# A change to a kernel

A Trainium2 kernel in raw Bass. Each change is traced through the code before it is run; then its result is given, and at the end why.

## The inputs

From the reference program:

~~~python
D_MODEL = 1024
BATCH = 1
SEQ = 512
DEPTH = 1
D_LRU = 1024
LRU_HEADS = 16
LRU_HEAD_DIM = D_LRU // LRU_HEADS
CONV_WIDTH = 4
LRU_C = 8.0
D_POOL = 512
POOL_WINDOWS = (2, 4, 8, 16)
POOL_GROUPS = len(POOL_WINDOWS)
POOL_GROUP_DIM = D_POOL // POOL_GROUPS
D_IN = 2 * D_LRU + D_POOL + 2 * D_MODEL
N_GROUPS = 4
EXPERTS_PER_GROUP = 8
N_EXPERTS = N_GROUPS * EXPERTS_PER_GROUP
TOP_K_EXPERT = 2
D_EXPERT = 512
EXPERT_BLOCK = 256
PLE_DIM = 256
EPS = 1e-6
kernel_name = "hybrid_rglru_pool_hmoe_ple"
_drawn_inputs = setup_inputs
def setup_inputs(seed: int = 0) -> dict:
    key = jax.random.key(seed)
    ks = jax.random.split(key, 32)
    L, D = DEPTH, D_MODEL
    nrm = lambda k, shape, scale: jax.random.normal(k, shape, jnp.float32) * scale
    a_lo, a_hi = 0.9 ** (1.0 / LRU_C), 0.999 ** (1.0 / LRU_C)
    a0 = jax.random.uniform(ks[9], (L, D_LRU), jnp.float32, a_lo, a_hi)
    return {
        "x": nrm(ks[0], (BATCH, SEQ, D), 1.0),
        "p": nrm(ks[1], (DEPTH, BATCH, SEQ, PLE_DIM), 1.0),
        "norm_mix_g": 1.0 + nrm(ks[2], (L, D), 0.05),
        "w_in": nrm(ks[3], (L, D, D_IN), D ** -0.5),
        "conv_w": nrm(ks[4], (L, CONV_WIDTH, D_LRU), CONV_WIDTH ** -0.5),
        "conv_b": nrm(ks[5], (L, D_LRU), 0.02),
        "w_rg": nrm(ks[6], (L, LRU_HEADS, LRU_HEAD_DIM, LRU_HEAD_DIM), LRU_HEAD_DIM ** -0.5),
        "b_rg": nrm(ks[7], (L, D_LRU), 0.02),
        "w_ig": nrm(ks[8], (L, LRU_HEADS, LRU_HEAD_DIM, LRU_HEAD_DIM), LRU_HEAD_DIM ** -0.5),
        "b_ig": nrm(ks[10], (L, D_LRU), 0.02),
        "lru_lambda": jnp.log(a0) - jnp.log1p(-a0),
        "w_pool": nrm(ks[11], (L, POOL_GROUPS, POOL_GROUP_DIM, POOL_GROUP_DIM), POOL_GROUP_DIM ** -0.5),
        "pool_scale": 1.0 + nrm(ks[12], (L, D_POOL), 0.05),
        "w_up_a": nrm(ks[13], (L, D_LRU, D), D_LRU ** -0.5),
        "w_up_b": nrm(ks[14], (L, D_POOL, D), D_POOL ** -0.5),
        "w_out": nrm(ks[15], (L, D, D), D ** -0.5),
        "norm_ffn_g": 1.0 + nrm(ks[16], (L, D), 0.05),
        "w_router_group": nrm(ks[17], (L, D, N_GROUPS), D ** -0.5),
        "b_router_group": nrm(ks[18], (L, N_GROUPS), 0.01),
        "w_router_expert": nrm(ks[19], (L, D, N_EXPERTS), D ** -0.5),
        "b_router_expert": nrm(ks[20], (L, N_EXPERTS), 0.01),
        "w_gate_e": nrm(ks[21], (L, N_EXPERTS, D, D_EXPERT), D ** -0.5),
        "w_up_e": nrm(ks[22], (L, N_EXPERTS, D, D_EXPERT), D ** -0.5),
        "w_down_e": nrm(ks[23], (L, N_EXPERTS, D_EXPERT, D), D_EXPERT ** -0.5),
        "norm_ple_g": 1.0 + nrm(ks[24], (L, D), 0.05),
        "w_ple": nrm(ks[25], (L, PLE_DIM, D), PLE_DIM ** -0.5),
        "w_ple_gate": nrm(ks[26], (L, D, D), D ** -0.5),
        "final_norm_g": 1.0 + nrm(ks[27], (D,), 0.05),
    }
def setup_inputs(seed=0):
    import zlib
    import numpy as np
    out = dict(_drawn_inputs(seed))
    spreads = {}
    factors = {'b_rg': 23.68,
     'b_ig': 17.827,
     'b_router_group': 3.137,
     'b_router_expert': 3.835,
     'norm_ple_g': 6.846}
    for name, (base, spread) in spreads.items():
        noise = np.random.default_rng([zlib.crc32(name.encode()), seed]).standard_normal(out[name].shape)
        drawn = base * np.exp(spread * noise) if base else spread * noise
        out[name] = __import__('jax').numpy.asarray(drawn.astype(out[name].dtype))
    for name, factor in factors.items():
        out[name] = (out[name] * factor).astype(out[name].dtype)
    return out
~~~

## The kernel

This version passes the check below. Parts that the changes do not touch are left out, as marked.

~~~python
from contextlib import ExitStack
import concourse.bass as bass
from concourse import mybir
ALU = mybir.AluOpType
ACT = mybir.ActivationFunctionType
AX = mybir.AxisListType
F32 = mybir.dt.float32
F32R = mybir.dt.float32r
BF16 = mybir.dt.bfloat16
I32 = mybir.dt.int32
U32 = mybir.dt.uint32
P = 128
# ... lines 13 to 15 left out
GELU_CUBIC = 0.044715
GELU_SCALE = 1.5957691216057308
# ... lines 18 to 24 stand in the diff
          w_gate_e, w_up_e, w_down_e, norm_ple_g, w_ple, w_ple_gate, final_norm_g, out):
    _, S, D = x.shape
    TT = S // P
    KD = D // P
# ... lines 29 to 31 left out
    NE = b_router_expert.shape[1]
    PG = NE // NG
    FE = w_gate_e.shape[3]
    KF = FE // P
    KP = p.shape[3] // P
# ... lines 37 to 43 stand in the diff
    blocks += [("out", 0, KD), ("out", TT, KD)]
    FIRST_MERGE = 5
    FIRST_OUT = len(blocks) - 2
    halves = [(n, h) for n, (_, _, kt) in enumerate(blocks) for h in range(kt // 4)]
# ... lines 48 to 55 left out
    y_rows = nc.dram_tensor("expert_rows", [2 * S, D], F32, kind="Internal").ap()
    y_halves = y_rows.rearrange("r (h d) -> (r h) d", h=2)
    ctx = ExitStack()
    with ctx:
        def sb(name, shape, dt=F32):
            return ctx.enter_context(nc.sbuf_tensor(name, shape, dt))
        def sem(name):
            return ctx.enter_context(nc.semaphore(name))
        def sb_twin(name, words):
            offset = -(-nc.sbuf_base // 32) * 32
            return sb(name, [P, words]), [
                nc.alloc_sbuf_tensor_at(f"{name}_rounded{w // SLOT}", [P, min(SLOT, words - w)], F32R, offset=offset + 4 * w)
                for w in range(0, words, SLOT)]
# ... lines 69 to 71 left out
        ring = ring_words[:, :].rearrange("p (s w) -> p s w", s=SLOTS)
        r1, (r1_r,) = sb_twin("r1", KD * S)
        r2, (r2_r,) = sb_twin("r2", KD * S)
        r3, (r3_r,) = sb_twin("r3", KD * S)
        r4, (r4_r,) = sb_twin("r4", NB * W)
        gain = sb("gain", [P, D])
        junk = sb("junk", [P, D])
# ... lines 79 to 81 left out
        u2 = r2[:, :].rearrange("p (i d) -> p i d", i=TT)
# ... lines 83 to 112 left out
        def gate_a(j):
            return (junk, gain)[j % 4 // 2][:, (j % 2) * S:(j % 2 + 1) * S]
# ... lines 115 to 132 stand in the diff
        tap = lambda j, c: prm[:, j * NX + c:j * NX + c + 1]
        col = lambda row, c: prm[:, row * NX + c:row * NX + c + 1]
# ... lines 135 to 137 left out
        ident = sb("ident", [P, P])
        before = sb("before", [P, P], BF16)
        ones = sb("ones", [P, P], BF16)
        iota = sb("iota", [P, C])
        token = sb("token", [P, TT])
# ... lines 143 to 153 left out
        el = sb("el", [P, TT, NE])
        cand = sb("cand", [P, TT, NE])
        oh1 = sb("oh1", [P, TT, NE])
# ... lines 157 to 168 stand in the diff
        small_in = sem("small_in")
        lru_in = sem("lru_in")
        gain_in = sem("gain_in")
        slot_full = [sem(f"slot_full{s}") for s in range(SLOTS)]
# ... lines 173 to 182 left out
        norm_done = sem("norm_done")
        dve_chain = sem("dve_chain")
        act_chain = sem("act_chain")
        ut_psum = sem("ut_psum")
# ... lines 187 to 228 left out
        eexp_ready = sem("eexp_ready")
        routed_ready = sem("routed_ready")
# ... lines 231 to 241 stand in the diff
        gate_up_psum = sem("gate_up_psum")
        sig_ready = sem("sig_ready")
        gated = sem("gated")
        hidden_ready = sem("hidden_ready")
        hT_psum = sem("hT_psum")
        hT_ready = sem("hT_ready")
        y_psum = sem("y_psum")
        y_stored = sem("y_stored")
        rows_taken = sem("rows_taken")
        scattered = [sem(f"scattered{b}") for b in range(4)]
        row_free = sem("row_free")
# ... lines 253 to 267 left out
        def slots_at(m):
            return 16 * (m // SLOTS + 1)
        bank_read = {"xa": conv_done, "xb": xb_copied, "ya": ya_used, "ga": gate_a_ready, "ua": up_a_used,
                     "gb": gate_b_ready, "ub": up_b_used, "out": h1_ready}
        def split_high(act, n, h):
            act.wait_ge(half_in[n % 2][h], 16 * sum(1 for m, g in halves if m <= n and m % 2 == n % 2 and g == h))
            nc.scalar.activation(high_half(n, h), whole_half(n, h), ACT.Copy).then_inc(high_ready, 1)
        def split_low(eng, api, n, h):
            eng.wait_ge(high_ready, halves.index((n, h)) + 1)
            api.tensor_tensor(low_half(n, h), whole_half(n, h), high_half(n, h),
                              ALU.subtract).then_inc(low_ready[low_engine[n, h]], 1)
        gate_steps = ((0, slice(0, KD)), (1, slice(0, KD // 2)), (1, slice(KD // 2, KD)))
        def gate_low(eng, api, step):
            h, ks = gate_steps[step]
# ... lines 282 to 287 stand in the diff
        def wslot(n, k):
            return ring[:, n % SLOTS, :].rearrange("p (k f) -> p k f", k=k)
        T_PLE = 0
        T_PG = T_PLE + 1
        s0 = T_PLE % SLOTS
        wple = ring[:, s0, 0:KP * D].rearrange("p (k n) -> p k n", k=KP)
        p_rows = ring[:, s0, KP * D:KP * D + TT * KP * P].rearrange("p (i n) -> p i n", i=TT)
# ... lines 295 to 304 left out
        def gate_part(kind, h):
            of = {"whole": ring[:, T_PG + h, :], "low": slot_r[T_PG + h][:, :], "high": slot_r[T_PG + 2 + h][:, :]}[kind]
# ... lines 307 to 309 left out
        def _(sp):
# ... lines 311 to 314 left out
            def small_loads():
# ... lines 316 to 327 left out
                sp.dma_start(wrt[:, :, 0:NG], w_router_group[0].rearrange("(p k) n -> p k n", p=P)).then_inc(lru_in, 16)
                sp.dma_start(wrt[:, :, NG:NL], w_router_expert[0].rearrange("(p k) n -> p k n", p=P)).then_inc(lru_in, 16)
                sp.dma_start(brt[:, 0:NG], b_router_group[0].partition_broadcast(P)).then_inc(lru_in, 16)
                sp.dma_start(brt[:, NG:NL], b_router_expert[0].partition_broadcast(P)).then_inc(lru_in, 16)
            for n, h in halves:
# ... lines 333 to 335 left out
                if n >= 2:
                    sp.wait_ge(tile_done, 4 * (n - 1))
                w, col0 = {"xa": (w_in, 0), "ya": (w_in, 1024), "xb": (w_in, 2048), "ga": (w_in, 2560), "gb": (w_in, 3584),
                           "ua": (w_up_a, 0), "ub": (w_up_b, 0), "out": (w_out, 0)}[kind]
                sp.dma_start(whole_half(n, h), dense(w, 4 * h, col0 + first * P)).then_inc(half_in[n % 2][h], 16)
# ... lines 341 to 391 stand in the diff
                sp.wait_ge(final_ready, q + 1)
                sp.dma_start(out[0, i * P:(i + 1) * P, part], u3[:, i, part]).then_inc(stored, 16)
            sp.wait_ge(stored, 16 * 2 * TT)
        @block.gpsimd
        def _(pool):
            steps = 0
            def after(ins):
                nonlocal steps
                steps += 1
                ins.then_inc(pool_step, 1)
                pool.wait_ge(pool_step, steps)
# ... lines 403 to 433 left out
            for g, w in enumerate(WINDOWS):
# ... lines 435 to 437 left out
                src, b, s = xbp[:, g, :], 0, 1
                while s < w:
                    dst = wsum[:, b, :]
                    after(nc.gpsimd.tensor_tensor(dst[:, PAD:W], src[:, PAD:W], src[:, PAD - s:W - s], ALU.add))
                    src, b, s = dst, 1 - b, 2 * s
                dst = wsum[:, b, :]
                after(nc.gpsimd.tensor_scalar(dst[:, PAD:W], src[:, PAD:W], 1.0 / w, None, ALU.mult))
                after(nc.gpsimd.tensor_tensor(dst[:, PAD:PAD + w], src[:, PAD:PAD + w], rcount[:, 0:w], ALU.mult))
                nc.gpsimd.tensor_tensor(xbp[:, g, PAD:W], dst[:, PAD:W], xbp[:, g, PAD:W],
                                        ALU.subtract).then_inc(pooled, 1)
                pool.wait_ge(pooled, g + 1)
            low(4)
# ... lines 450 to 455 stand in the diff
            last_row = pool.to_reg(4 * S - 1)
            def release_row(n0, m):
# ... lines 458 to 476 stand in the diff
        def _(act):
            steps = 0
            def after(ins):
                nonlocal steps
                steps += 1
                ins.then_inc(act_chain, 1)
                act.wait_ge(act_chain, steps)
            act.dma_start(gain[:, :], norm_mix_g[0].partition_broadcast(P)).then_inc(gain_in, 16)
            def norm(q, src):
                after(nc.scalar.activation(junk[:, :], src, ACT.Square, accum_out=ssq[:, q:q + 1]))
                nc.scalar.activation(std[:, q:q + 1], ssq[:, q:q + 1], ACT.Sqrt, bias=eps[:, 0:1],
                                     scale=1.0 / D).then_inc(std_done, 1)
# ... lines 489 to 585 left out
            act.dma_start(gain[:, :], norm_ffn_g[0].partition_broadcast(P)).then_inc(gain_in, 16)
# ... lines 587 to 592 left out
            def copy_logits(part):
                act.wait_ge(lgT_psum, part + 1)
# ... lines 595 to 630 stand in the diff
                act.wait_ge(slot_full[T_PG + h], last + slots_at(T_PG + h))
                nc.scalar.activation(gate_part("high", h)[:, ks, :], gate_part("whole", h)[:, ks, :],
                                     ACT.Copy).then_inc(pg_high_ready, 1)
            def copy_ple(q):
                act.wait_ge(ple_psum, q + 1)
                nc.scalar.activation(ple[:, q // 2, (q % 2) * HALF:(q % 2 + 1) * HALF], ple_bank(q)[:, :],
                                     ACT.Copy).then_inc(ple_ready, 1)
            act.wait_ge(pT_psum, 1)
            nc.scalar.activation(pT[:, 0, :], bank[6][:, :], ACT.Copy).then_inc(pT0_ready, 1)
# ... lines 640 to 666 left out
        def _(dve):
            v = nc.vector
            steps = 0
            def after(ins):
                nonlocal steps
                steps += 1
                ins.then_inc(dve_chain, 1)
                dve.wait_ge(dve_chain, steps)
# ... lines 675 to 681 left out
            def uT_split(q, high=uT_high, low=uT_low):
                i, h = q // 2 % TT, q % 2
                dve.wait_ge(ut_ready, q + 1)
                part = slice(4 * h, 4 * h + 4), slice(i * P, (i + 1) * P)
# ... lines 686 to 783 left out
            for t, (kind, c) in enumerate(tiles):
# ... lines 785 to 801 left out
                if kind == "out":
                    residual(c)
                    if c == TT:
                        dve.wait_ge(gain_in, 32)
                    if c >= TT:
# ... lines 807 to 816 stand in the diff
                after(v.tensor_reduce(best, scores, AX.X, ALU.max))
                after(v.tensor_tensor(cands, scores, bc(best, n), ALU.is_equal))
                after(v.scalar_tensor_tensor(out=cands, in0=cands, scalar=-float(C),
                                             in1=iota[:, 0:n].unsqueeze(1).to_broadcast([P, TT, n]),
# ... lines 821 to 830 stand in the diff
            after(v.tensor_tensor(lg[:, :, :], bank[1][:, 0:TT * 64].rearrange("p (i n) -> p i n", i=TT)[:, :, 0:NL],
                                  brt[:, :].unsqueeze(1).to_broadcast([P, TT, NL]), ALU.add))
# ... lines 833 to 841 left out
            v.tensor_tensor(routed_bf[:, :, :], oh1[:, :, :], oh2[:, :, :], ALU.add).then_inc(routed_ready, 1)
            v.tensor_tensor(g4[:, 0, :, :], gl, bc(t4[:, 0, :], NG), ALU.subtract).then_inc(gdiff_ready, 1)
            v.tensor_tensor(t4[:, 6, :], t4[:, 4, :], t4[:, 2, :], ALU.subtract).then_inc(ediff_ready, 1)
            after(v.tensor_tensor(routed[:, :, :], oh1[:, :, :], oh2[:, :, :], ALU.add))
            dve.wait_ge(places_psum, 1)
# ... lines 847 to 854 stand in the diff
            after(v.tensor_scalar(t4[:, 9, :], t4[:, 7, :], 1.0, None, ALU.add))
            after(v.tensor_tensor(t4[:, 9, :], t4[:, 9, :], t4[:, 8, :], ALU.mult))
            after(v.reciprocal(t4[:, 10, :], t4[:, 9, :]))
            after(v.tensor_tensor(t4[:, 11, :], t4[:, 10, :], t4[:, 7, :], ALU.mult))
            info_row = info[:, 0:NE, :, 0].rearrange("p e i -> p i e")
# ... lines 860 to 909 stand in the diff
                dve.wait_ge(y_in[k][i], 16)
                ins = v.tensor_tensor(h1[:, i, :], h1[:, i, :], y_back[:, i, k, :], ALU.add)
# ... lines 912 to 917 left out
            dve.wait_ge(gain_in, 48)
# ... lines 919 to 934 left out
            for q in range(2 * TT):
# ... lines 936 to 940 left out
                if h == 1:
                    dve.wait_ge(h3_ready, q + 1)
                    for g in range(2):
                        part = slice(g * HALF, (g + 1) * HALF)
# ... lines 945 to 951 left out
        def _(pe):
            def mm(*a, **k):
                return nc.tensor.matmul(*a, **k)
# ... lines 955 to 987 left out
            for t, (kind, c) in enumerate(tiles):
                n = block_of[kind, c]
                k_tiles = blocks[n][2]
                dst = bank[t % 4][:, :]
# ... lines 992 to 1028 left out
            def logits(part):
                for k in range(KD):
                    at = 64 * (k % 2)
# ... lines 1032 to 1053 left out
            for i in range(TT):
                dst = bank[5][:, i * NE:(i + 1) * NE]
                mm(dst, before[:, :], routed_bf[:, i, :], start=True, stop=(i == 0))
                for j in range(i):
                    mm(dst, ones[:, :], routed_bf[:, j, :], start=False, stop=(j == i - 1))
# ... lines 1059 to 1125 stand in the diff
                for k in range(KP):
                    ins = nc.tensor.transpose(bank[6 + k][:, i * P:(i + 1) * P], p_rows[:, i, k * P:(k + 1) * P], ident[:, :])
            ins.then_inc(pT_psum, 1)
            def transpose_u3(i):
# ... lines 1130 to 1137 stand in the diff
                for h in range(2):
                    q = 2 * i + h
# ... lines 1140 to 1191 left out
~~~

## The check

Each version is built for the chip and then run in the instruction-level simulator with its race detector on. The run must end, and the outputs must be finite and agree with the reference within bounds. A version can fail by a data race, a semaphore race, a deadlock, NaN or inf, wrong values, a read of memory that it has not written, or a refusal by the build. The simulator fills memory that was never written with NaN and refuses most reads of bytes that still belong to an earlier tile.

## Change 1, to the kernel above

~~~diff
--- before.py
+++ after.py
@@ -18,7 +18,6 @@
 SLOTS = 8
 SLOT = 4096
 C = 64
-UNROLL = 8
 BIG = 1e30
 def build(nc, x, p, norm_mix_g, w_in, conv_w, conv_b, w_rg, b_rg, w_ig, b_ig, lru_lambda, w_pool, pool_scale,
           w_up_a, w_up_b, w_out, norm_ffn_g, w_router_group, b_router_group, w_router_expert, b_router_expert,
@@ -37,7 +36,13 @@
     NL = NG + NE
     HALF = D // 2
     FAR = 4096
-    assert NE % UNROLL == 0 and (3 * UNROLL) % SLOTS == 0 and S == 512 and D == 1024
+    PAIRS = NE // 2
+    assert NE % 4 == 0 and (3 * NE) % SLOTS == 0 and S == 512 and D == 1024
+    loads = [(0, 0), (1, 0)]
+    for e in range(1, NE):
+        loads += [(0, e), (1, e), (2, e - 1)]
+    loads += [(2, NE - 1)]
+    load_of = {matrix: n for n, matrix in enumerate(loads)}
     blocks = [("xa", 0, KD), ("xb", 0, KD), ("ya", 0, KD), ("xa", 4, KD), ("ya", 4, KD)]
     for j in (0, 4):
         blocks += [("gb", j, KD), ("ub", j, NB), ("ga", j, KD), ("ua", j, KD)]
@@ -115,18 +120,16 @@
         lgT = r4[:, 0:S]
         logit_parts = (slice(0, (TT - 1) * P), slice((TT - 1) * P, S))
         yrow = r4[:, 0:4 * HALF].rearrange("p (b d) -> p b d", b=4)
-        xT = junk[:, :].rearrange("p (b k c) -> p b k c", b=2, k=KD)
-        o = 0
-        def r3_part(n):
-            nonlocal o
-            o += n
-            return r3[:, o - n:o]
-        xrow = r3_part(HALF)
-        hT = r3_part(KF * C).rearrange("p (k c) -> p k c", k=KF)
-        sig = r3_part(FE // 2)
-        hid = r3_part(FE // 2)
-        pick = r3_part(2 * TT * C).rearrange("p (b i c) -> p b i c", b=2, i=TT)
-        pinfo = r3_part(2 * TT * 2).rearrange("p (b i c) -> p b i c", b=2, i=TT)
+        xT = junk[:, :].rearrange("p (k e c) -> p k e c", k=KD, e=2)
+        xrow = gain[:, :]
+        u2_low = r2_r[:, :].rearrange("p (i d) -> p i d", i=TT)
+        u2_high = r3_r[:, :].rearrange("p (i d) -> p i d", i=TT)
+        pick_words, (pick_rounded,) = sb_twin("pick", TT * 2 * C)
+        pick = pick_words[:, :].rearrange("p (i e c) -> p i e c", i=TT, e=2)
+        pick_r = pick_rounded[:, :].rearrange("p (i e c) -> p i e c", i=TT, e=2)
+        hT = sb("hT", [P, KF, C])
+        sig = sb("sig", [P, FE // 2])
+        hid = sb("hid", [P, FE // 2])
         vecs = sb("vecs", [P, P])
         NV = 8 * NX + NB
         prm = sb("prm", [P, NV])
@@ -157,12 +160,12 @@
         oh2 = sb("oh2", [P, TT, NE])
         routed = sb("routed", [P, TT, NE])
         routed_bf = sb("routed_bf", [P, TT, NE], BF16)
-        place = sb("place", [P, NE + 1, TT])
-        info = sb("info", [P, NE + 1, TT, 2])
+        place = sb("place", [P, NE, TT])
+        info = sb("info", [P, NE, TT, 2])
         rounds_i = sb("rounds_i", [P, 1], I32)
         row_base = sb("row_base", [P, 1])
-        row_i = sb("row_i", [P, UNROLL], U32)
-        gate_c = sb("gate_c", [P, UNROLL])
+        row_i = sb("row_i", [P, NE], U32)
+        gate_c = sb("gate_c", [P, NE])
         bank = [ctx.enter_context(nc.psum_tensor(f"bank{b}", [P, 512], F32)) for b in range(8)]
         x_in = [sem(f"x_in{i}") for i in range(TT)]
         x_back = [sem(f"x_back{i}") for i in range(TT)]
@@ -231,11 +234,14 @@
         places_psum = sem("places_psum")
         rounds_ready = sem("rounds_ready")
         next_round = sem("next_round")
+        u2_high_ready = sem("u2_high_ready")
+        u2_low_ready = sem("u2_low_ready")
         pick_ready = sem("pick_ready")
         xrow_psum = sem("xrow_psum")
         xrow_ready = sem("xrow_ready")
         xT_psum = sem("xT_psum")
         xT_ready = sem("xT_ready")
+        info_made = sem("info_made")
         info_psum = sem("info_psum")
         info_ready = sem("info_ready")
         gate_psum = sem("gate_psum")
@@ -282,6 +288,10 @@
             eng.wait_ge(pg_high_ready, step + 1)
             api.tensor_tensor(gate_part("low", h)[:, ks, :], gate_part("whole", h)[:, ks, :], gate_part("high", h)[:, ks, :],
                               ALU.subtract).then_inc(pg_low_ready[step], 1)
+        def split_u2(eng, api, i):
+            eng.wait_ge(u2_high_ready, i + 1)
+            eng.wait_ge(ut_psum, 2 * (TT + i) + 2)
+            api.tensor_tensor(u2_low[:, i, :], u2[:, i, :], u2_high[:, i, :], ALU.subtract).then_inc(u2_low_ready, 1)
         def lows_at(n, h):
             at = [x for x in halves if low_engine[x] == low_engine[n, h]]
             return low_ready[low_engine[n, h]], at.index((n, h)) + 1
@@ -341,51 +351,48 @@
                 if (n, h) == (FIRST_OUT, 1):
                     for i in range(TT):
                         sp.dma_start(h1[:, i, :], x[0, i * P:(i + 1) * P, :]).then_inc(x_back[i], 16)
-            def load_expert(m, e):
-                w, dst = (w_gate_e, w_up_e, w_down_e)[m % 3], ring[:, m % SLOTS, :]
-                of = w[0, e] if isinstance(e, int) else w[0, bass.ds(e, 1)].rearrange("o f n -> (o f) n")
-                if m % 3 < 2:
-                    src = of.rearrange("(p k) n -> p (k n)", p=P)
+            def load_expert(n):
+                which, e = loads[n % (3 * NE)]
+                dst = ring[:, n % SLOTS, :]
+                if which < 2:
+                    src = (w_gate_e, w_up_e)[which][0, e].rearrange("(p k) n -> p (k n)", p=P)
                 else:
-                    src = of.rearrange("(h p j) n -> p h (j n)", h=2, p=P)
+                    src = w_down_e[0, e].rearrange("(h p j) n -> p h (j n)", h=2, p=P)
                     dst = dst.rearrange("p (h w) -> p h w", h=2)
-                sp.dma_start(dst, src).then_inc(slot_full[m % SLOTS], 16)
+                sp.dma_start(dst, src).then_inc(slot_full[n % SLOTS], 16)
             for m, n in ((0, FIRST_OUT), (6, FIRST_OUT), (3, FIRST_OUT + 1), (4, FIRST_OUT + 1),
                          (1, FIRST_OUT + 2), (2, FIRST_OUT + 2), (5, FIRST_OUT + 2), (7, FIRST_OUT + 2)):
                 sp.wait_ge(tile_done, 4 * n)
                 if m == 7:
                     sp.wait_ge(logits_psum, 1)
-                load_expert(m, m // 3)
+                load_expert(m)
             sp.wait_ge(rounds_ready, 1)
             wg = w_ple_gate[0].rearrange("(k p) n -> p k n", p=P)
             rounds = sp.value_load(rounds_i[0:1, 0:1], min_val=1, max_val=S // C)
-            final = sp.snap(rounds * (NE // UNROLL) - 1)
+            final = sp.snap(rounds * NE - NE)
             with sp.Fori(0, rounds) as r:
-                with sp.Fori(0, NE // UNROLL) as g:
-                    it = sp.snap(r * (NE // UNROLL) + g)
-                    n0 = sp.snap(it * UNROLL)
-                    after_body = sp.snap((g * UNROLL + UNROLL) % NE)
-                    def wait_expert_read(m):
-                        q = m - SLOTS
-                        sp.wait_ge((gate_psum, gate_up_psum, y_psum)[q % 3], n0 + (q // 3 + 1))
-                    for m in range(SLOTS, 3 * UNROLL):
-                        wait_expert_read(m)
-                        load_expert(m, g * UNROLL + m // 3)
-                    with sp.If(it < final):
-                        for m in range(3 * UNROLL, 3 * UNROLL + SLOTS):
-                            wait_expert_read(m)
-                            load_expert(m, after_body + (m // 3 - UNROLL))
-                    with sp.Else():
-                        wait_expert_read(3 * UNROLL)
-                        sp.dma_start(wple, w_ple[0].rearrange("(k p) n -> p k n", p=P)).then_inc(slot_full[s0], 16)
-                        sp.dma_start(p_rows, p[0, 0].rearrange("(i p) n -> p i n", p=P)).then_inc(slot_full[s0], 16)
-                        wait_expert_read(3 * UNROLL + 1)
-                        sp.dma_start(wslot(T_PG, KD), wg[:, :, 0:HALF]).then_inc(slot_full[T_PG], 16)
+                n0 = sp.snap(r * NE)
+                def wait_expert_read(n):
+                    which, e = loads[n - SLOTS]
+                    sp.wait_ge((gate_psum, gate_up_psum, y_psum)[which], n0 + (e + 1))
+                for n in range(SLOTS, 3 * NE):
+                    wait_expert_read(n)
+                    load_expert(n)
+                with sp.If(n0 < final):
+                    for n in range(3 * NE, 3 * NE + SLOTS):
+                        wait_expert_read(n)
+                        load_expert(n)
+                with sp.Else():
+                    wait_expert_read(3 * NE)
+                    sp.dma_start(wple, w_ple[0].rearrange("(k p) n -> p k n", p=P)).then_inc(slot_full[s0], 16)
+                    sp.dma_start(p_rows, p[0, 0].rearrange("(i p) n -> p i n", p=P)).then_inc(slot_full[s0], 16)
+                    for h in range(2):
+                        wait_expert_read(3 * NE + T_PG + h)
+                        sp.dma_start(wslot(T_PG + h, KD), wg[:, :, h * HALF:(h + 1) * HALF]).then_inc(slot_full[T_PG + h], 16)
             sp.wait_ge(row_free, rounds * NE + 4)
             for i in range(TT):
                 for k in range(2):
                     sp.dma_start(y_back[:, i, k, :], y_rows[k * S + i * P:k * S + (i + 1) * P, :]).then_inc(y_in[k][i], 16)
-            sp.dma_start(wslot(T_PG + 1, KD), wg[:, :, HALF:D]).then_inc(slot_full[T_PG + 1], 16)
             sp.dma_start(final_gain, final_norm_g.partition_broadcast(P)).then_inc(final_gain_in, 16)
             for q in range(2 * TT):
                 i, part = q // 2, slice((q % 2) * HALF, (q % 2 + 1) * HALF)
@@ -450,6 +457,7 @@
             low(5)
             pool.wait_ge(tile_done, 4 * FIRST_OUT)
             nc.gpsimd.memset(lgT, 0.0).then_inc(lgT_cleared, 1)
+            split_u2(pool, nc.gpsimd, TT - 1)
             pool.wait_ge(rounds_ready, 1)
             rounds = pool.value_load(rounds_i[0:1, 0:1], min_val=1, max_val=S // C)
             pool.sem_inc(row_free, 4)
@@ -458,19 +466,18 @@
                 pool.wait_ge(scattered[m % 4], n0 * 4 + 16 * (m // 4 + 1))
                 pool.sem_inc(row_free, 1)
             with pool.Fori(0, rounds) as r:
-                with pool.Fori(0, NE // UNROLL) as g:
-                    n0 = pool.snap((r * (NE // UNROLL) + g) * UNROLL)
-                    for m in range(UNROLL):
-                        pool.wait_ge(y_stored, n0 + (m + 2))
-                        pool.sem_inc(rows_taken, 1)
-                        nc.gpsimd.indirect_dma_start(
-                            out=y_halves, out_offset=bass.IndirectOffsetOnAxis(ap=row_i[:, m:m + 1], axis=0),
-                            in_=yrow[:, m % 4, :], in_offset=None, bounds_check=last_row,
-                            oob_is_err=False).then_inc(scattered[m % 4], 16)
-                        if m >= 2:
-                            release_row(n0, m - 2)
-                    for m in (UNROLL - 2, UNROLL - 1):
-                        release_row(n0, m)
+                n0 = pool.snap(r * NE)
+                for e in range(NE):
+                    pool.wait_ge(y_stored, n0 + (e + 2))
+                    pool.sem_inc(rows_taken, 1)
+                    nc.gpsimd.indirect_dma_start(
+                        out=y_halves, out_offset=bass.IndirectOffsetOnAxis(ap=row_i[:, e:e + 1], axis=0),
+                        in_=yrow[:, e % 4, :], in_offset=None, bounds_check=last_row,
+                        oob_is_err=False).then_inc(scattered[e % 4], 16)
+                    if e >= 2:
+                        release_row(n0, e - 2)
+                for e in (NE - 2, NE - 1):
+                    release_row(n0, e)
             gate_low(pool, nc.gpsimd, 0)
             gate_low(pool, nc.gpsimd, 2)
         @block.scalar
@@ -595,36 +602,51 @@
                 act.wait_ge(lgT_cleared, 1)
                 nc.scalar.activation(lgT[0:NL, logit_parts[part]], bank[0][0:NL, logit_parts[part]],
                                      ACT.Copy).then_inc(lgT_ready, 1)
+            def u2_round(i):
+                act.wait_ge(norm_done, TT + i + 1)
+                nc.scalar.activation(u2_high[:, i, :], u2[:, i, :], ACT.Copy).then_inc(u2_high_ready, 1)
+            for i in range(TT - 1):
+                u2_round(i)
             copy_logits(0)
             copy_transposed(4 * TT - 2, u2T, (4, 5, 6, 7))
             copy_transposed(4 * TT - 1, u2T, (4, 5, 6, 7))
+            u2_round(TT - 1)
             copy_logits(1)
             act.wait_ge(gdiff_ready, 1)
             nc.scalar.activation(g4[:, 3, :, :], g4[:, 0, :, :], ACT.Exp).then_inc(gexp_ready, 1)
             act.wait_ge(ediff_ready, 1)
             nc.scalar.activation(t4[:, 7, :], t4[:, 6, :], ACT.Exp).then_inc(eexp_ready, 1)
+            def copy_rows(at, h):
+                act.wait_ge(xrow_psum, at + (h + 1))
+                nc.scalar.activation(xrow[:, h * HALF:(h + 1) * HALF], bank[6 + h][:, :], ACT.Copy).then_inc(xrow_ready, 1)
+            def copy_xT(at, h):
+                act.wait_ge(xT_psum, at + (h + 1))
+                nc.scalar.activation(xT[:, 4 * h:4 * h + 4, :, :].rearrange("p k e c -> p k (e c)"),
+                                     bank[6 + h][:, :].rearrange("p (k n) -> p k n", k=4), ACT.Copy).then_inc(xT_ready, 1)
+            def first_pair(at):
+                copy_rows(at, 0)
+                copy_rows(at, 1)
+                copy_xT(at, 0)
+                copy_xT(at, 1)
             act.wait_ge(norm_done, 2 * TT)
-            act.dma_start(gain[:, :], norm_ple_g[0].partition_broadcast(P)).then_inc(gain_in, 16)
+            first_pair(0)
             act.wait_ge(rounds_ready, 1)
             rounds = act.value_load(rounds_i[0:1, 0:1], min_val=1, max_val=S // C)
-            def copy_rows(n):
-                act.wait_ge(xrow_psum, n)
-                nc.scalar.activation(xrow, bank[0][:, :], ACT.Copy).then_inc(xrow_ready, 1)
-            def copy_xT(b, n):
-                act.wait_ge(xT_psum, n)
-                nc.scalar.activation(xT[:, b, :, :].rearrange("p (h j) c -> p j h c", h=2),
-                                     bank[4][:, :].rearrange("p (j h c) -> p j h c", j=4, h=2), ACT.Copy).then_inc(xT_ready, 1)
-            copy_rows(1)
-            copy_xT(0, 1)
             with act.Fori(0, rounds) as r:
-                with act.Fori(0, NE // UNROLL) as g:
-                    n0 = act.snap((r * (NE // UNROLL) + g) * UNROLL)
-                    for m in range(UNROLL):
-                        b = m % 2
-                        act.wait_ge(gate_up_psum, n0 + (m + 1))
-                        nc.scalar.activation(sig, bank[2][:, 0:FE // 2], ACT.Sigmoid).then_inc(sig_ready, 1)
-                        copy_rows(n0 + (m + 2))
-                        copy_xT(1 - b, n0 + (m + 2))
+                n0 = act.snap(r * NE)
+                for e in range(NE):
+                    act.wait_ge(gate_up_psum, n0 + (e + 1))
+                    if e >= 1:
+                        act.wait_ge(hidden_ready, n0 + e)
+                    nc.scalar.activation(sig[:, :], bank[2 + e % 2][:, 0:FE // 2], ACT.Sigmoid).then_inc(sig_ready, 1)
+                    if e < NE - 2:
+                        at = n0 + (2 * (e // 2 + 1))
+                        copy_rows(at, e % 2)
+                        if e % 2 == 1:
+                            copy_xT(at, 0)
+                            copy_xT(at, 1)
+                first_pair(n0 + NE)
+            act.dma_start(gain[:, :], norm_ple_g[0].partition_broadcast(P)).then_inc(gain_in, 16)
             last = act.snap(rounds * (16 * 3 * NE // SLOTS))
             def gate_high(step):
                 h, ks = gate_steps[step]
@@ -807,10 +829,14 @@
                         normalise(c, by_tile(h1[:, c - TT, :]), u2[:, c - TT, :].rearrange("p (k q) -> p q k", k=KD), by_tile)
                 if low_engine.get((n + 1, t % 4)) == "vector":
                     split_low(dve, v, n + 1, t % 4)
+            split_u2(dve, v, 0)
+            split_u2(dve, v, 1)
             for part in range(2):
                 dve.wait_ge(lgT_psum, part + 1)
                 dve.wait_ge(lgT_cleared, 1)
                 v.tensor_copy(lgT[64:64 + NL, logit_parts[part]], bank[0][64:64 + NL, logit_parts[part]]).then_inc(lgT_ready2, 1)
+                if part == 0:
+                    split_u2(dve, v, 2)
             def bc(ap, n):
                 return ap.unsqueeze(2).to_broadcast([P, ap.shape[1], n])
             def first_max(scores, n, best, index, cands, onehot):
@@ -821,10 +847,10 @@
                                              op0=ALU.mult, op1=ALU.add))
                 after(v.tensor_reduce(index, cands, AX.X, ALU.min))
                 after(v.tensor_tensor(onehot, cands, bc(index, n), ALU.is_equal))
-            def make_pick(b, e):
-                where = place[:, e, :] if isinstance(e, int) else place[:, bass.ds(e, 1), :].rearrange("p o i -> p (o i)")
-                v.tensor_tensor(pick[:, b, :, :], iota[:, :].unsqueeze(1).to_broadcast([P, TT, C]), bc(where, C),
-                                ALU.is_equal).then_inc(pick_ready, 1)
+            def make_pick(pair):
+                where = place[:, 2 * pair:2 * pair + 2, :].rearrange("p e i -> p i e")
+                v.tensor_tensor(pick_r[:, :, :, :], iota[:, :].unsqueeze(1).unsqueeze(1).to_broadcast([P, TT, 2, C]),
+                                where.unsqueeze(3).to_broadcast([P, TT, 2, C]), ALU.is_equal).then_inc(pick_ready, 1)
             gl = lg[:, :, 0:NG]
             dve.wait_ge(logits_psum, 1)
             dve.wait_ge(lru_in, 16 * 9)
@@ -847,8 +873,7 @@
             after(v.scalar_tensor_tensor(out=cand[:, :, :], in0=bank[5][:, 0:TT * NE].rearrange("p (i e) -> p i e", i=TT),
                                          scalar=1.0, in1=routed[:, :, :], op0=ALU.add, op1=ALU.mult))
             after(v.tensor_scalar(place[:, 0:NE, :].rearrange("p e i -> p i e"), cand[:, :, :], -1.0, None, ALU.add))
-            make_pick(0, 0)
-            after(v.tensor_scalar(place[:, NE, :], place[:, 0, :], -float(C), None, ALU.add))
+            make_pick(0)
             dve.wait_ge(gexp_ready, 1)
             after(v.tensor_reduce(t4[:, 8, :], g4[:, 3, :, :], AX.X, ALU.add))
             dve.wait_ge(eexp_ready, 1)
@@ -860,50 +885,54 @@
             info_gate = info[:, 0:NE, :, 1].rearrange("p e i -> p i e")
             after(v.tensor_tensor(cand[:, :, :], oh1[:, :, :], bc(t4[:, 10, :], NE), ALU.mult))
             after(v.tensor_tensor(el[:, :, :], oh2[:, :, :], bc(t4[:, 11, :], NE), ALU.mult))
-            after(v.tensor_tensor(info_gate, cand[:, :, :], el[:, :, :], ALU.add))
-            after(v.scalar_tensor_tensor(out=info_row, in0=oh2[:, :, :], scalar=2.0 * S, in1=bc(token[:, :], NE),
-                                         op0=ALU.mult, op1=ALU.add))
-            after(v.tensor_copy(info[:, NE, :, :], info[:, 0, :, :]))
+            v.tensor_tensor(info_gate, cand[:, :, :], el[:, :, :], ALU.add).then_inc(info_made, 1)
+            v.scalar_tensor_tensor(out=info_row, in0=oh2[:, :, :], scalar=2.0 * S, in1=bc(token[:, :], NE),
+                                   op0=ALU.mult, op1=ALU.add).then_inc(info_made, 1)
             after(v.tensor_reduce(t4[:, 0, 0:1], bank[5][:, TT * NE:(TT + 1) * NE], AX.X, ALU.max))
             v.tensor_scalar(rounds_i[:, :], t4[:, 0, 0:1], 1.0 / C, 0.5 - 0.5 / C, ALU.mult, ALU.add).then_inc(rounds_ready, 1)
-            def make_info(b, e):
-                src = info[:, e, :, :] if isinstance(e, int) else \
-                    info[:, bass.ds(e, 1), :, :].rearrange("p o i c -> p (o i) c")
-                v.tensor_copy(pinfo[:, b, :, :], src).then_inc(pick_ready, 1)
-            def take_info(at):
-                v.tensor_scalar(row_i[:, at:at + 1], bank[1][:, 0:1], row_base[:, 0:1], None, ALU.add).then_inc(info_ready, 1)
-                v.tensor_copy(gate_c[:, at:at + 1], bank[1][:, 1:2]).then_inc(info_ready, 1)
-            make_info(0, 0)
+            def take_info(e, at):
+                dve.wait_ge(info_psum, at)
+                v.tensor_scalar(row_i[:, e:e + 1], bank[1][:, 0:1], row_base[:, 0:1], None, ALU.add).then_inc(info_ready, 1)
+                v.tensor_copy(gate_c[:, e:e + 1], bank[1][:, 1:2]).then_inc(info_ready, 1)
+            def scale_y(n0, e):
+                dve.wait_ge(y_psum, n0 + (e + 1))
+                dve.wait_ge(row_free, n0 + (e + 1))
+                v.tensor_scalar(yrow[:, e % 4, :], bank[5][:, :], gate_c[:, e:e + 1], None, ALU.mult).then_inc(y_stored, 1)
+            def copy_hT(n0, e):
+                dve.wait_ge(hT_psum, n0 + (e + 1))
+                v.tensor_copy(hT[:, :, :].rearrange("p (h j) c -> p j h c", h=2),
+                              bank[4][:, 0:FE // 2].rearrange("p (j h c) -> p j h c", j=2, h=2)).then_inc(hT_ready, 1)
+            take_info(0, 1)
+            take_info(1, 2)
+            make_pick(1)
             dve.wait_ge(rounds_ready, 1)
-            dve.wait_ge(info_psum, 1)
-            take_info(0)
             dve.sem_inc(y_stored, 1)
             rounds = dve.value_load(rounds_i[0:1, 0:1], min_val=1, max_val=S // C)
             with dve.Fori(0, rounds) as r:
-                with dve.Fori(0, NE // UNROLL) as g:
-                    n0 = dve.snap((r * (NE // UNROLL) + g) * UNROLL)
-                    for m in range(UNROLL):
-                        b = m % 2
-                        nxt = g * UNROLL + (m + 1)
-                        make_pick(1 - b, nxt)
-                        make_info(1 - b, nxt)
-                        dve.wait_ge(sig_ready, n0 + (m + 1))
-                        v.tensor_tensor(sig, sig, bank[2][:, 0:FE // 2], ALU.mult).then_inc(gated, 1)
-                        dve.wait_ge(gated, n0 + (m + 1))
-                        v.tensor_tensor(hid.rearrange("p (j q) -> p q j", j=2), sig.rearrange("p (q j) -> p q j", j=2), bank[2][:, FE // 2:FE].rearrange(
-                            "p (q j) -> p q j", j=2), ALU.mult).then_inc(hidden_ready, 1)
-                        dve.wait_ge(hT_psum, n0 + (m + 1))
-                        v.tensor_copy(hT.rearrange("p (h j) c -> p j h c", h=2),
-                                      bank[3][:, 0:FE // 2].rearrange("p (j h c) -> p j h c", j=2, h=2)).then_inc(hT_ready, 1)
-                        dve.wait_ge(info_psum, n0 + (m + 2))
-                        take_info((m + 1) % UNROLL)
-                        dve.wait_ge(y_psum, n0 + (m + 1))
-                        dve.wait_ge(row_free, n0 + (m + 1))
-                        v.tensor_scalar(yrow[:, m % 4, :], bank[5][:, :], gate_c[:, m:m + 1], None,
-                                        ALU.mult).then_inc(y_stored, 1)
-                dve.wait_ge(pick_ready, r * (2 * NE) + 2 * (NE + 1))
+                n0 = dve.snap(r * NE)
+                for e in range(NE):
+                    gate_up = bank[2 + e % 2]
+                    dve.wait_ge(sig_ready, n0 + (e + 1))
+                    v.tensor_tensor(sig[:, :], sig[:, :], gate_up[:, 0:FE // 2], ALU.mult).then_inc(gated, 1)
+                    dve.wait_ge(gated, n0 + (e + 1))
+                    v.tensor_tensor(hid[:, :].rearrange("p (j q) -> p q j", j=2), sig[:, :].rearrange("p (q j) -> p q j", j=2),
+                                    gate_up[:, FE // 2:FE].rearrange("p (q j) -> p q j", j=2), ALU.mult).then_inc(hidden_ready, 1)
+                    if e % 2 == 0 and e < NE - 2:
+                        take_info(e + 2, n0 + (e + 3))
+                    if e >= 1:
+                        scale_y(n0, e - 1)
+                    copy_hT(n0, e)
+                    if e % 2 == 1 and e < NE - 2:
+                        take_info(e + 2, n0 + (e + 3))
+                        if e < NE - 3:
+                            make_pick(e // 2 + 2)
+                scale_y(n0, NE - 1)
                 v.tensor_scalar(place[:, :, :], place[:, :, :], -float(C), None, ALU.add).then_inc(next_round, 1)
                 dve.wait_ge(next_round, r + 1)
+                make_pick(0)
+                take_info(0, n0 + (NE + 1))
+                take_info(1, n0 + (NE + 2))
+                make_pick(1)
             dve.wait_ge(pT_psum, 1)
             v.tensor_copy(pT[:, 1, :], bank[7][:, :]).then_inc(pT1_ready, 1)
             def add_choice(i, k):
@@ -1059,67 +1088,89 @@
             for i in range(TT):
                 ins = mm(bank[5][:, TT * NE:(TT + 1) * NE], ones[:, :], routed_bf[:, i, :], start=(i == 0), stop=(i == TT - 1))
             ins.then_inc(places_psum, 1)
-            def gather(b):
+            def gather(h):
+                for i in range(TT):
+                    for part in (u2_high, u2_low):
+                        ins = mm(bank[6 + h][:, :], pick_r[:, i, :, :].rearrange("p e c -> p (e c)"),
+                                 part[:, i, h * HALF:(h + 1) * HALF], start=(i == 0 and part is u2_high),
+                                 stop=(i == TT - 1 and part is u2_low))
+                ins.then_inc(xrow_psum, 1)
+            def gather_info(e):
                 for i in range(TT):
                     for h in range(2):
-                        ins = mm(bank[0][h * C:(h + 1) * C, :], pick[:, b, i, :], u2[:, i, h * HALF:(h + 1) * HALF],
-                                 start=(i == 0), stop=(i == TT - 1))
-                ins.then_inc(xrow_psum, 1)
-            def gather_info(b):
-                for i in range(TT):
-                    for h in range(2):
-                        ins = mm(bank[1][h * C:(h + 1) * C, 0:2], pick[:, b, i, :], pinfo[:, b, i, :],
+                        ins = mm(bank[1][h * C:(h + 1) * C, 0:2], pick[:, i, e % 2, :], info[:, e, i, :],
                                  start=(i == 0), stop=(i == TT - 1))
                 ins.then_inc(info_psum, 1)
-            def transpose_x():
-                for j in range(4):
-                    ins = nc.tensor.transpose(bank[4][:, j * P:(j + 1) * P], xrow[:, j * P:(j + 1) * P], ident[:, :])
+            def transpose_x(at, h):
+                pe.wait_ge(xrow_ready, at + (h + 1))
+                for k in range(4):
+                    ins = nc.tensor.transpose(bank[6 + h][:, k * P:(k + 1) * P],
+                                              xrow[:, (4 * h + k) * P:(4 * h + k + 1) * P], ident[:, :])
                 ins.then_inc(xT_psum, 1)
-            pe.wait_ge(pick_ready, 1)
-            gather(0)
-            pe.wait_ge(pick_ready, 2)
-            gather_info(0)
-            pe.wait_ge(xrow_ready, 1)
-            transpose_x()
+            def gate_and_up(n0, e):
+                for which in range(2):
+                    n = load_of[which, e]
+                    pe.wait_ge(slot_full[n % SLOTS], n0 * (16 * 3 // SLOTS) + slots_at(n))
+                    w = wslot(n, KD)
+                    for k in range(KD):
+                        if which == 0 and e % 2 == 0 and k % 4 == 0:
+                            pe.wait_ge(xT_ready, n0 + (e + 1 + k // 4))
+                        for h in range(2):
+                            ins = mm(bank[2 + e % 2][h * C:(h + 1) * C, which * (FE // 2):(which + 1) * (FE // 2)],
+                                     xT[:, k, e % 2, :], w[:, k, h * (FE // 2):(h + 1) * (FE // 2)],
+                                     start=(k == 0), stop=(k == KD - 1))
+                    ins.then_inc(gate_up_psum if which else gate_psum, 1)
+            def down(n0, e):
+                n = load_of[2, e]
+                pe.wait_ge(slot_full[n % SLOTS], n0 * (16 * 3 // SLOTS) + slots_at(n))
+                pe.wait_ge(y_stored, n0 + (e + 1))
+                pe.wait_ge(hT_ready, n0 + (e + 1))
+                w = wslot(n, KF)
+                for k in range(KF):
+                    for h in range(2):
+                        ins = mm(bank[5][h * C:(h + 1) * C, :], hT[:, k, :], w[:, k, h * HALF:(h + 1) * HALF],
+                                 start=(k == 0), stop=(k == KF - 1))
+                ins.then_inc(y_psum, 1)
+            def transpose_hidden(n0, e):
+                pe.wait_ge(hidden_ready, n0 + (e + 1))
+                for j in range(2):
+                    ins = nc.tensor.transpose(bank[4][:, j * P:(j + 1) * P], hid[:, j * P:(j + 1) * P], ident[:, :])
+                ins.then_inc(hT_psum, 1)
+            def first_pair(n0, picks):
+                pe.wait_ge(pick_ready, picks)
+                gather(0)
+                gather(1)
+                transpose_x(n0, 0)
+                transpose_x(n0, 1)
+                pe.wait_ge(info_made, 2)
+                gather_info(0)
+                pe.wait_ge(info_ready, n0 * 2 + 2)
+                gather_info(1)
+            pe.wait_ge(u2_low_ready, TT)
+            first_pair(0, 1)
             rounds = pe.value_load(rounds_i[0:1, 0:1], min_val=1, max_val=S // C)
             with pe.Fori(0, rounds) as r:
-                with pe.Fori(0, NE // UNROLL) as g:
-                    it = pe.snap(r * (NE // UNROLL) + g)
-                    n0 = pe.snap(it * UNROLL)
-                    laps = pe.snap(it * (16 * 3 * UNROLL // SLOTS))
-                    for m in range(UNROLL):
-                        b = m % 2
-                        pe.wait_ge(xT_ready, n0 + (m + 1))
-                        for which in range(2):
-                            n = 3 * m + which
-                            pe.wait_ge(slot_full[n % SLOTS], laps + slots_at(n))
-                            w = wslot(n, KD)
-                            for k in range(KD):
-                                for h in range(2):
-                                    ins = mm(bank[2][h * C:(h + 1) * C, which * (FE // 2):(which + 1) * (FE // 2)],
-                                             xT[:, b, k, :], w[:, k, h * (FE // 2):(h + 1) * (FE // 2)],
-                                             start=(k == 0), stop=(k == KD - 1))
-                            ins.then_inc(gate_up_psum if which else gate_psum, 1)
-                        pe.wait_ge(pick_ready, n0 * 2 + 2 * (m + 2))
-                        gather(1 - b)
-                        pe.wait_ge(hidden_ready, n0 + (m + 1))
-                        for j in range(2):
-                            ins = nc.tensor.transpose(bank[3][:, j * P:(j + 1) * P], hid[:, j * P:(j + 1) * P], ident[:, :])
-                        ins.then_inc(hT_psum, 1)
-                        pe.wait_ge(info_ready, n0 * 2 + 2 * (m + 1))
-                        gather_info(1 - b)
-                        pe.wait_ge(xrow_ready, n0 + (m + 2))
-                        transpose_x()
-                        n = 3 * m + 2
-                        pe.wait_ge(slot_full[n % SLOTS], laps + slots_at(n))
-                        pe.wait_ge(y_stored, n0 + (m + 1))
-                        pe.wait_ge(hT_ready, n0 + (m + 1))
-                        w = wslot(n, KF)
-                        for k in range(KF):
-                            for h in range(2):
-                                ins = mm(bank[5][h * C:(h + 1) * C, :], hT[:, k, :], w[:, k, h * HALF:(h + 1) * HALF],
-                                         start=(k == 0), stop=(k == KF - 1))
-                        ins.then_inc(y_psum, 1)
+                n0 = pe.snap(r * NE)
+                for e in range(NE):
+                    gate_and_up(n0, e)
+                    if e < NE - 2:
+                        pe.wait_ge(pick_ready, r * PAIRS + (e // 2 + 2))
+                        gather(e % 2)
+                        if e % 2 == 0:
+                            pe.wait_ge(info_ready, n0 * 2 + 2 * (e + 2))
+                            gather_info(e + 2)
+                    if e >= 1:
+                        down(n0, e - 1)
+                    if e % 2 == 1 and e < NE - 2:
+                        transpose_x(n0 + (e + 1), 0)
+                        transpose_x(n0 + (e + 1), 1)
+                    transpose_hidden(n0, e)
+                    if e % 2 == 1 and e < NE - 2:
+                        pe.wait_ge(info_ready, n0 * 2 + 2 * (e + 2))
+                        gather_info(e + 2)
+                down(n0, NE - 1)
+                pe.wait_ge(info_ready, n0 * 2 + 2 * NE)
+                first_pair(n0 + NE, r * PAIRS + (PAIRS + 1))
             last = pe.snap(rounds * (16 * 3 * NE // SLOTS))
             pe.wait_ge(slot_full[s0], last + slots_at(T_PLE) + 16)
             for i in range(TT):
@@ -1130,8 +1181,8 @@
                 transpose_rows(2 * (2 * TT + i), u3, (4, 5, 6, 7))
                 transpose_rows(2 * (2 * TT + i) + 1, u3, (4, 5, 6, 7))
             pe.wait_ge(y_stored, rounds * NE + 1)
-            pe.wait_ge(xT_ready, rounds * NE + 1)
-            pe.wait_ge(info_ready, rounds * (2 * NE) + 2)
+            pe.wait_ge(xT_ready, rounds * NE + 2)
+            pe.wait_ge(info_ready, rounds * (2 * NE) + 4)
             pe.wait_ge(pT0_ready, 1)
             pe.wait_ge(pT1_ready, 1)
             for i in range(TT):
~~~

### Trace

1. The diff in order, with NE=32, C=64, KD=8, TT=4.
 - Constants: `UNROLL` goes; `PAIRS`=16; `loads` orders weights (gate, up of e, then down of e-1).
 - Buffers: `xT` keeps all of `junk` in a new layout, `xrow` becomes all of `gain`; `u2_low` is r2 and `u2_high` r3; `pick`, `hT`, `sig`, `hid` get own space; `place`, `info` lose a column; `row_i`, `gate_c` grow to NE.
 - Semaphores: `u2_high_ready`, `u2_low_ready`, `info_made`.
 - SP: `load_expert(n)` by the new order; the second gate half is loaded earlier.
 - Pool: `split_u2` of tile 3; scatter loop of 32.
 - ACT: `u2_round`, `copy_rows`, `copy_xT` by pairs through banks 6 and 7; norm_ple gain load moved after the loop.
 - DVE: splits, pair picks, `take_info`, `scale_y`, `copy_hT`.
 - PE: `gather` to banks 6/7, `gather_info` to bank 1, gate/up to banks 2/3, hidden transposes to bank 4, down to bank 5; a `first_pair` closes each round; final waits are renumbered.

2. Does the in-place split lose u2? `u2_low` and `u2` are the same bytes. `u2_round(i)` reads u2 after `norm_done` TT+i+1, and the split waits `u2_high_ready` i+1 and `ut_psum` 2*(TT+i)+2, so the rounding and transposes of tile i are over. Tile 3 waits 4 and 16. Four increments reach `u2_low_ready` 4, which PE waits for. Closed for those readers. The earlier tenants of r3 are in lines left out.

3. Are weights consumed in load order? PE takes (0,0),(1,0),(0,1),(1,1),(2,0)..., exactly `loads`. Load n=8 replaces load 0, (0,0), after `gate_psum` n0+1. Load 96 replaces load 88. Laps per round are 96/8=12, or 192 semaphore counts, and `n0 * 6` with n0=32 is 192. Closed.

4. Pair counts in round 0. The prologue `first_pair` gives `xrow_psum` 2 and `xT_psum` 2. At e=0, `gather(0)` gives 3; ACT has `at`=2 and waits 3. At e=1, `gather(1)` gives 4; ACT copies, then PE `transpose_x(2, h)` waits `xrow_ready` 3 and 4, and ACT waits `xT_psum` 3 and 4. At e=2, gate waits `xT_ready` 3 and 4. At e=29 ACT waits `xrow_psum` 32; the closing pair uses 33 and 34. All match.

5. Is bank 6 safe inside the loop? `transpose_x(.,0)` overwrites bank 6 after `xrow_ready` says it was copied. The next `gather(0)`, at e=2, follows gate's `xT_ready` waits 3 and 4, so both copies out of banks 6 and 7 have ended. The closing gather is similarly covered by gate at e=30. xT itself is overwritten only after `xT_psum`, which follows gate_and_up of the odd expert on PE; the Trainium skill's TensorE page has matmuls complete in program order. Closed inside the loop.

6. Picks and info. `make_pick(1)` follows `take_info(1, 2)`, so `info_psum` 2 shows pick's reads finished. At e=0, PE waits `pick_ready` 2 and `info_ready` 4 before `gather_info(2)`; at e=1 it waits 6. DVE supplies 6 after `take_info(2, 3)`. At e=1 `make_pick(2)` follows `info_psum` 4. Last pick made in the loop is at e=27, pair 15. Then `make_pick(0)` of the next round is count r*16+17, which PE waits for. Closed.

7. Is there a cycle? At e=1, `down(0)` needs `y_stored` 1 (the `sem_inc`) and `hT_ready` 1 (DVE at e=0). DVE `scale_y(0)` needs `y_psum` 1 and `row_free` 1, already 4. Then `copy_hT(1)` waits for transposes PE issues next. The hT overwrite is after `y_psum` 1; the sig overwrite is after `hidden_ready`. At e=31 `down(31)` lets `scale_y` finish, and `first_pair` then waits for a pick DVE can make. No cycle.

8. gain and junk as buffers. ACT waits `norm_done` 2*TT before writing xrow over the ffn gain. After the loop, the gain DMA is issued once `xT_psum` n0+NE+2 has shown the last transposes read xrow. Closed. `row_i[:, 0:1]` rewritten after `scale_y(31)`, whose `row_free` 32, less the starting 4, covers scatters to expert 27. Closed.

9. What happens to banks 6 and 7 after the last round? The closing PE `first_pair` writes bank 6 and bank 7 with `transpose_x(n0, 0)` and `transpose_x(n0, 1)`, and increments `xT_psum`. ACT then runs `copy_xT(at, 0)` and `copy_xT(at, 1)`, which read `bank[6 + h][:, :]` and increment `xT_ready` to rounds*NE+1 and +2. PE goes on: `wait_ge(info_made, 2)`, already met; `gather_info(0)`; `wait_ge(info_ready, n0 * 2 + 2)`; `gather_info(1)`. It leaves the loop, waits `slot_full[s0]`, and runs `nc.tensor.transpose(bank[6 + k][:, i * P:(i + 1) * P], p_rows...)`. These lines are contiguous, nothing left out between them.

10. Could one of those waits carry ACT's reads? `info_ready` comes from DVE `take_info(0, n0 + (NE + 1))`, which waits only on `info_psum`, a PE increment; DVE's last wait on an ACT increment is `sig_ready` of expert 31, before the closing copies. `slot_full[s0]` comes from SP DMAs behind `wait_expert_read(3 * NE)`, load 88: loads[88] is (0, 30), since 88=2+3*28+2 is matrix (2, 28). Correction: entry 2+3*(e-1)+j with e=29, j=2 is (2, 28), so SP waits `y_psum` n0+29, again a PE event long before. PE's own latest ACT wait is `xrow_ready` n0+NE+2, incremented before ACT starts `copy_xT(at, 0)`.

11. Is the covering wait elsewhere? `pe.wait_ge(xT_ready, rounds * NE + 2)` stands after the p_rows transposes, so it comes too late. In the old kernel xT went through bank 4 and the late position protected only bank 4's users' successors, while p_rows had banks 6 and 7 to itself. ACT's later `wait_ge(pT_psum, 1)` orders only its pT copy, not its earlier reads against PE's writes.

12. Consequence: PE writes bank 6 (then bank 7) with no order against ACT's reads of all 128 partitions of the same bank. The Trainium skill's PSUM page makes a TensorE write with a ScalarE read on one bank and quadrant a collision, and asks for a semaphore guard per bank. That the speculative xT is never used does not remove the access.

13. Remaining: `make_pick` has three free dims per operand, which is what tensor_tensor holds. Gather operands are both float32r, written through rounded views; info gathers use plain fp32 views of both. Growth is about 5 KiB and the total cannot be formed. Whether SP's `y_back` and `final_gain` loads overlap r2 or r3, which the closing gather still reads, depends on lines left out.

14. Weighing: counts, slots and loop-internal buffers close. The one missing order is at loop exit on banks 6 and 7, and it is absent on every schedule, for any number of rounds. The values would probably still be right, so the race detector is expected to name it first: PE's p transposes against ACT's last `copy_xT`.

Verdict before the run: it fails with a data race (chance of passing: 9 in 100).

### Result

The version read memory that it had not written, or went out of bounds.

~~~text
RuntimeError: Attempt to read data for sbuf tensor pick (id: 25) accessed memory that's potentially conflicting with
  - pick_rounded0_61 (line 72, 
~~~

## Trying a fix

The message says that a read through `pick` touches bytes that conflict with `pick_rounded0`, its float32r twin. Change 1 makes `make_pick` write only `pick_r`, while `gather_info` takes its stationary operand from `pick`, the fp32 handle. No instruction writes through `pick`, so the first `gather_info(0)` is refused. Step 13 accepted the two views. Line 72 belongs to the listed `pick_rounded0` entry, and the message is cut there. The repair supplies a plain fp32 pick beside the rounded one and keeps `info` unrounded. `el`, `cand`, `oh1` and `oh2` hold 128 words each, one tile of a pair, and likely have no reader once `info_made` is 2. The missing order of steps 9 to 12 is mended as well, and `y_back` likely overlaps the words that the closing gather reads.

~~~diff
--- before.py
+++ after.py
@@ -126,5 +126,4 @@
         u2_high = r3_r[:, :].rearrange("p (i d) -> p i d", i=TT)
         pick_words, (pick_rounded,) = sb_twin("pick", TT * 2 * C)
-        pick = pick_words[:, :].rearrange("p (i e c) -> p i e c", i=TT, e=2)
         pick_r = pick_rounded[:, :].rearrange("p (i e c) -> p i e c", i=TT, e=2)
         hT = sb("hT", [P, KF, C])
@@ -160,4 +159,5 @@
         oh2 = sb("oh2", [P, TT, NE])
         routed = sb("routed", [P, TT, NE])
+        plain = [t[:, :, :].rearrange("p i e -> p (i e)") for t in (el, cand, oh1, oh2)]
         routed_bf = sb("routed_bf", [P, TT, NE], BF16)
         place = sb("place", [P, NE, TT])
@@ -391,4 +391,5 @@
                         sp.dma_start(wslot(T_PG + h, KD), wg[:, :, h * HALF:(h + 1) * HALF]).then_inc(slot_full[T_PG + h], 16)
             sp.wait_ge(row_free, rounds * NE + 4)
+            sp.wait_ge(xrow_psum, rounds * NE + 2)
             for i in range(TT):
                 for k in range(2):
@@ -848,8 +849,15 @@
                 after(v.tensor_reduce(index, cands, AX.X, ALU.min))
                 after(v.tensor_tensor(onehot, cands, bc(index, n), ALU.is_equal))
-            def make_pick(pair):
+            def make_plain(pair):
+                for i in range(TT):
+                    v.tensor_tensor(plain[i].rearrange("p (e c) -> p e c", e=2),
+                                    iota[:, :].unsqueeze(1).to_broadcast([P, 2, C]),
+                                    bc(place[:, 2 * pair:2 * pair + 2, i], C), ALU.is_equal).then_inc(pick_ready, 1)
+            def make_pick(pair, with_plain=True):
                 where = place[:, 2 * pair:2 * pair + 2, :].rearrange("p e i -> p i e")
                 v.tensor_tensor(pick_r[:, :, :, :], iota[:, :].unsqueeze(1).unsqueeze(1).to_broadcast([P, TT, 2, C]),
                                 where.unsqueeze(3).to_broadcast([P, TT, 2, C]), ALU.is_equal).then_inc(pick_ready, 1)
+                if with_plain:
+                    make_plain(pair)
             gl = lg[:, :, 0:NG]
             dve.wait_ge(logits_psum, 1)
@@ -874,5 +882,5 @@
                                          scalar=1.0, in1=routed[:, :, :], op0=ALU.add, op1=ALU.mult))
             after(v.tensor_scalar(place[:, 0:NE, :].rearrange("p e i -> p i e"), cand[:, :, :], -1.0, None, ALU.add))
-            make_pick(0)
+            make_pick(0, False)
             dve.wait_ge(gexp_ready, 1)
             after(v.tensor_reduce(t4[:, 8, :], g4[:, 3, :, :], AX.X, ALU.add))
@@ -903,4 +911,6 @@
                 v.tensor_copy(hT[:, :, :].rearrange("p (h j) c -> p j h c", h=2),
                               bank[4][:, 0:FE // 2].rearrange("p (j h c) -> p j h c", j=2, h=2)).then_inc(hT_ready, 1)
+            dve.wait_ge(info_made, 2)
+            make_plain(0)
             take_info(0, 1)
             take_info(1, 2)
@@ -1099,5 +1109,5 @@
                 for i in range(TT):
                     for h in range(2):
-                        ins = mm(bank[1][h * C:(h + 1) * C, 0:2], pick[:, i, e % 2, :], info[:, e, i, :],
+                        ins = mm(bank[1][h * C:(h + 1) * C, 0:2], plain[i][:, (e % 2) * C:(e % 2 + 1) * C], info[:, e, i, :],
                                  start=(i == 0), stop=(i == TT - 1))
                 ins.then_inc(info_psum, 1)
@@ -1137,5 +1147,5 @@
                     ins = nc.tensor.transpose(bank[4][:, j * P:(j + 1) * P], hid[:, j * P:(j + 1) * P], ident[:, :])
                 ins.then_inc(hT_psum, 1)
-            def first_pair(n0, picks):
+            def first_pair(n0, picks, plains):
                 pe.wait_ge(pick_ready, picks)
                 gather(0)
@@ -1144,9 +1154,10 @@
                 transpose_x(n0, 1)
                 pe.wait_ge(info_made, 2)
+                pe.wait_ge(pick_ready, plains)
                 gather_info(0)
                 pe.wait_ge(info_ready, n0 * 2 + 2)
                 gather_info(1)
             pe.wait_ge(u2_low_ready, TT)
-            first_pair(0, 1)
+            first_pair(0, 1, 5)
             rounds = pe.value_load(rounds_i[0:1, 0:1], min_val=1, max_val=S // C)
             with pe.Fori(0, rounds) as r:
@@ -1155,5 +1166,5 @@
                     gate_and_up(n0, e)
                     if e < NE - 2:
-                        pe.wait_ge(pick_ready, r * PAIRS + (e // 2 + 2))
+                        pe.wait_ge(pick_ready, r * (5 * PAIRS) + 5 * (e // 2 + 2))
                         gather(e % 2)
                         if e % 2 == 0:
@@ -1171,7 +1182,9 @@
                 down(n0, NE - 1)
                 pe.wait_ge(info_ready, n0 * 2 + 2 * NE)
-                first_pair(n0 + NE, r * PAIRS + (PAIRS + 1))
+                picks = r * (5 * PAIRS) + 5 * (PAIRS + 1)
+                first_pair(n0 + NE, picks, picks)
             last = pe.snap(rounds * (16 * 3 * NE // SLOTS))
             pe.wait_ge(slot_full[s0], last + slots_at(T_PLE) + 16)
+            pe.wait_ge(xT_ready, rounds * NE + 2)
             for i in range(TT):
                 for k in range(KP):
@@ -1182,5 +1195,4 @@
                 transpose_rows(2 * (2 * TT + i) + 1, u3, (4, 5, 6, 7))
             pe.wait_ge(y_stored, rounds * NE + 1)
-            pe.wait_ge(xT_ready, rounds * NE + 2)
             pe.wait_ge(info_ready, rounds * (2 * NE) + 4)
             pe.wait_ge(pT0_ready, 1)
~~~

Each handle is now read as it was written, and no space is added. A pair gives `pick_ready` 1 plus 4 counts, so PE waits for 5 per pair, and each plain pick is rewritten only after `take_info` has shown the info gathers done. `xT_ready` and `xrow_psum` waits order the loop exit and cannot form a cycle, since the closing pair always runs. Risks are a left-out reader of `el`, `cand`, `oh1` or `oh2`, and another fault that the refused read hid. Chance of passing: 66 in 100.

The patched version passed the check.

The run confirms that reads and writes of picks now agree by name and that nothing stops this version; it was not run on a chip. The added order at banks 6 and 7 was not tested alone. "PE waits for 5 per pair" is not true of the first gather, which waits for 1. The `xrow_psum` wait rests on a guess about `y_back`, whose place stands in left-out lines. The reuse of `el`, `cand`, `oh1` and `oh2` rests on left-out lines too. Each pair takes four more DVE writes. For the refused read the patch only quiets the check: the second pick holds the same values as the first.

## Why change 1 failed

The message names the two tensors, and the rule is inferred from it and from the patched run: most reads under one tensor's name are refused where the bytes were last written under another tensor laid over them. Before the change the pick was part of r3, written by `make_pick` and read by both gathers under that one fp32 name, so no such read of the pick existed.

The first fault is the checker's alone. The twin sits at `offset + 4 * w` with w = 0, both types are 4 bytes wide, the values are 0 and 1, and `pick_ready` orders the write before the read. A chip would read the same bytes.

The trace in hindsight. Step 13 is right that the "info gathers use plain fp32 views of both", but it took that for enough: it checked dtype and assumed that sharing bytes makes a view readable. Step 6's counts hold, but it closed the picks by counts alone. Asking who writes `pick` under that name would have found no line. By contrast `u2` is read under r2 before `u2_low` is written, and the gathers then read `r2_r`.

Step 14 and the verdict were false in what they expected to stop the run first, a data race: the fault at banks 6 and 7 lies after the loop, while a read of `pick` already comes in the prologue.

That second fault stands in the printed code, as steps 9 to 12 found. The failing version stopped earlier, so no run showed the race. The patched version lacks it, because `wait_ge(xT_ready, rounds * NE + 2)` now stands before the p_rows transposes.

To carry over. When a change allocates two tensors over the same bytes for two dtypes, find for each read the last writer of its bytes, and see that it wrote under the tensor name that the read uses. For most reads, equal bytes and a correct semaphore do not satisfy this checker without that.
